# Recurrent, attention and feed-forward layers ending in a product-key expert layer

A Trainium2 kernel in raw Bass, and a series of changes to it. Each change is traced through the code, then its result is given.

Weight chunks stream by DMA into the four-slot buffer ring; TensorE multiplies them into psD and ScalarE evacuates the results, ordered by `s_w`, `s_chunk` and `s_dev`. In the last layer, peer, VectorE picks 16 experts per head for 16 groups (two 128-token halves, eight heads), and Pool gathers 16 rows of `expert_down` and 16 of `expert_up` per token and group into the GROW buffers, one semaphore of `s_gb` per buffer. VectorE dots the down rows with XTOK and adds the even up rows into ACC and ACB, while TensorE adds the odd up rows through DIAG into psY and psN for the first half and psB for the second. There residual also adds H2 through an identity product, last merges the sums, and root supplies the final norm. The counters `s_usev` and `s_uset` tell Pool when a GROW buffer may be refilled.

## The inputs

The reference program's inputs, by name, type and shape:

~~~text
x: float32 [1, 256, 1024]
meta_tokens: float32 [16, 1024]
g_mix_pre: float32 [1, 1024]
w_in: float32 [1, 1024, 6160]
w_gate_up: float32 [1, 16, 512]
b_gate: float32 [1, 512]
gla_norm_g: float32 [1, 4, 256]
w_o_gla: float32 [1, 1024, 1024]
a_re: float32 [1, 64, 64]
a_im: float32 [1, 64, 64]
log_step: float32 [1, 64]
b_re: float32 [1, 64, 64, 16]
b_im: float32 [1, 64, 64, 16]
c_re: float32 [1, 64, 16, 64]
c_im: float32 [1, 64, 16, 64]
d_skip: float32 [1, 1024]
w_glu: float32 [1, 1024, 2048]
b_glu: float32 [1, 2048]
w_out: float32 [1, 1024, 1024]
g_mix_post: float32 [1, 1024]
g_ffn_pre: float32 [1, 1024]
w_ff1: float32 [1, 1024, 4096]
w_ff2: float32 [1, 4096, 1024]
g_ffn_post: float32 [1, 1024]
mem_2: float32 [1, 256, 1024]
g_mix_2: float32 [1, 1024]
w_in_2: float32 [1, 1024, 2312]
conv_w_2: float32 [1, 4, 512]
conv_b_2: float32 [1, 512]
b_igate_2: float32 [1, 4]
b_fgate_2: float32 [1, 4]
g_mhead_2: float32 [1, 512]
sinks_2: float32 [1, 8]
w_out_2: float32 [1, 1024, 1024]
g_cross_2: float32 [1, 1024]
g_mem_2: float32 [1, 1024]
w_xq_2: float32 [1, 1024, 1024]
w_xk_2: float32 [1, 1024, 1024]
w_xv_2: float32 [1, 1024, 1024]
w_xo_2: float32 [1, 1024, 1024]
g_ffn_2: float32 [1, 1024]
w_pq_2: float32 [1, 1024, 2048]
sub_keys1_2: float32 [1, 128, 128]
sub_keys2_2: float32 [1, 128, 128]
expert_down_2: float32 [1, 16384, 1024]
expert_up_2: float32 [1, 16384, 1024]
g_final_2: float32 [1024]
~~~

## The kernel

This version passes the check below. Parts that the changes do not touch are left out, as marked.

~~~python
from contextlib import ExitStack
import numpy as np
import concourse.bass as bass
from concourse import mybir
F32 = mybir.dt.float32
I32 = mybir.dt.int32
U32 = mybir.dt.uint32
ALU = mybir.AluOpType
ACT = mybir.ActivationFunctionType
AX = mybir.AxisListType
P = 128
D = 1024
KT = D // P
EPS = 1e-6
SEQ, META = 256, 16
T1 = META + SEQ
T2 = SEQ
CW = 256
RING = 4
FF = 4 * D
GH, GDK, GDV, GCH = 4, 128, 256, 64
GSTART = [0] + [META + GCH * i for i in range(SEQ // GCH)]
TOK1 = [(0, META), (META, P), (META + P, P)]
SG, SN, SHG = 64, 64, 16
ST = SG * SN // P
SHALF = 8
MH, MQK, MV = 4, 64, 128
AH, AKV, ADH = 8, 2, 64
XH, XD = 4, 256
PH, PK, PTOP, PEXP = 8, 128, 16, 128 * 128
MQK_SCALE = MQK ** -0.5
MAGIC = 1.5 * 2.0 ** 23
NEG = -1.0e30
MAXNEG = -3.0e38
COLS = {}
# ... lines 36 to 42 left out
NCOLS = _n
STREAM = [("u", 4), ("qk", 4), ("r", 4), ("zg", 4), ("zs", 4), ("v", 4), ("w_glu", 8), ("w_o_gla", 4),
          ("w_out", 4), ("w_ff1", 16), ("w_ff2", 16),
          ("xk", 4), ("xv", 4), ("mqk_mo", 4), ("aq_mv", 4), ("w_out_2", 4), ("xq", 4), ("xo", 4), ("pq", 8)]
FIRST = {}
# ... lines 48 to 51 left out
NCHUNK = _n
# ... lines 53 to 63 left out
    def chunks(m):
        kk, n = m.shape
        return m.reshape(kk // D, KT, P, n // CW, CW).transpose(3, 0, 2, 1, 4).reshape(-1, P, KT * CW)
# ... lines 67 to 85 left out
    def cmat(m):
        o = np.zeros((2, SN, ST, 2, SHG), np.float32)
        for i in range(2):
            o[i, :, :, i, :] = m[:, i].transpose(2, 0, 1)
        return o.reshape(P, ST, 2 * SHG)
    def bmat(m):
        m = m.reshape(8, 4, 2, SN, SHG)
        o = np.zeros((4, 2, SHG, 8, 2, SN), np.float32)
        for i in range(2):
            o[:, i, :, :, i, :] = m[:, :, i].transpose(1, 3, 0, 2)
        return o.reshape(P, 8, P)
# ... lines 97 to 108 left out
def build(nc, a):
    ctx = ExitStack()
    def sb(name, shape, dt=F32):
        return ctx.enter_context(nc.sbuf_tensor(name, shape, dt))
    def sem(name):
        return ctx.enter_context(nc.semaphore(name))
    ring = sb("ring", [P, RING, KT, CW])
    feat = sb("feat", [P, 10, 8, T1])
    H, XN, SQ, UU, YS, QK, RR, ZG, ZS, EX = (feat[:, i] for i in range(10))
    FFH = feat[:, 3:7].rearrange("p s k t -> p (s k) t")
    VT = sb("VT", [P, 3, D])
# ... lines 120 to 126 left out
    RT = sb("RT", [P, 2, T1])
# ... lines 128 to 132 left out
    def carve(shape):
        n = int(np.prod(shape))
        v = arena[:, at[0]:at[0] + n]
        at[0] += n
        assert at[0] <= 16384, at[0]
        if len(shape) == 2:
            v = v.rearrange("p (a b) -> p a b", a=shape[0])
        if len(shape) == 3:
            v = v.rearrange("p (a b c) -> p a b c", a=shape[0], b=shape[1])
        return v
    COS = carve([SHALF, T1])
    SIN = carve([SHALF, T1])
    BD = [carve([8, P]) for _ in range(2)]
    CM = [carve([ST, 2 * SHG]) for _ in range(3)]
    P1, P2, WW, ZZ, R1, R2 = ([carve([2, T1]) for _ in range(2)] for _ in range(6))
    s5_end = at[0]
    SEL = VT[:, 0].rearrange("p (q c) -> p q c", q=8)
    LT = carve([3, ST])
    at[0] = 0
    GA, GB, GC, GE, GF, GI, GK = (carve([GH, T1]) for _ in range(7))
    GS = carve([4, GH, GDV])
    KST = carve([3, GH, GDK])
    SCT = carve([3, GH, P])
    prm = RR[0:ST].rearrange("p k t -> p (k t)")
    psD = ctx.enter_context(nc.psum_tensor("psD", [P, 4, 512], F32))
    psB = ctx.enter_context(nc.psum_tensor("psB", [P, 2, 512], F32))
    psY = ctx.enter_context(nc.psum_tensor("psY", [P, 512], F32))
    psN = ctx.enter_context(nc.psum_tensor("psN", [P, 512], F32))
# ... lines 161 to 182 left out
    def counter(eng, s):
        n = [0]
        def link(ins):
            n[0] += 1
            ins.then_inc(s, 1)
            eng.wait_ge(s, n[0])
        return link
    def repeat(eng, n, body):
        if n == 1:
            body(0)
        else:
            with eng.Fori(0, n, 1) as it:
                body(it)
    def col(name, k, n=1):
        c = COLS[name][0] + k
        return cols[:, c:c + n]
    block = ctx.enter_context(nc.Block())
    def norm_act(i, x, ready, n, T, width=D):
        nc.scalar.wait_ge(ready, n)
        nc.scalar.activation(SQ[:, 4:8, 0:T], x[:, 4:8], ACT.Square).then_inc(s_sqa, 1)
        nc.scalar.wait_ge(s_ms, i + 1)
        nc.scalar.activation(RT[:, 0, 0:T], psN[:, 0:T], ACT.Sqrt, bias=epsc[:, 0:1],
                             scale=1.0 / width).then_inc(s_rt, 1)
    def norm_pe(i, T):
        nc.tensor.wait_ge(s_sqa, i + 1)
        nc.tensor.wait_ge(s_sqv, i + 1)
        for k in range(KT):
            mm = nc.tensor.matmul(psN[:, 0:T], ones[:, :], SQ[:, k, 0:T], start=(k == 0), stop=(k == KT - 1))
        mm.then_inc(s_ms, 1)
    def norm_dve(i, x, ready, n, T, gain, out, link):
# ... lines 213 to 219 left out
        ins.then_inc(s_xn, 1)
    def dense_pe(first, n, x, T, hook=None):
        def body(it):
            for j in range(RING):
                c = first + RING * it + j
                nc.tensor.wait_ge(s_w[j], (first // RING + it + 1) * 16)
                if first + j >= 2:
                    nc.tensor.wait_ge(s_dev, first + j - 1 + RING * it)
                for m in range(2):
                    for k in range(KT):
# ... lines 230 to 234 left out
        repeat(nc.tensor, n, body)
    def dense_act(first, n, T, out):
        def body(it):
            for j in range(RING):
                nc.scalar.wait_ge(s_chunk, first + j + 1 + RING * it)
                out(it, j, psD[:, 2 * (j % 2):2 * (j % 2) + 2, 0:T]).then_inc(s_dev, 1)
        repeat(nc.scalar, n, body)
    def region(i, n=P):
        return prm[:, i * P:i * P + n]
    def poly(out, x, coef, link):
        link(nc.vector.tensor_scalar(out, x, float(coef[-1]), None, ALU.mult))
        for c in coef[-2::-1]:
            link(nc.vector.scalar_tensor_tensor(out=out, in0=out, scalar=float(c), in1=x, op0=ALU.add, op1=ALU.mult))
# ... lines 248 to 258 left out
    FRI = prm[:, 14 * P:16 * P]
    FR, FI = FRI[:, 0:P], FRI[:, P:2 * P]
    LST, DT, D1, D2, D3 = (prm[:, 16 * P + 2 * i:16 * P + 2 * i + 2] for i in range(5))
    BR, BI = (s[:, 0:4].rearrange("p k t -> p (k t)")[:, 0:8 * P].rearrange("p (q n) -> p q n", q=8) for s in (ZG, ZS))
# ... lines 263 to 361 left out
    def s5_bu(j):
# ... lines 363 to 368 left out
        for c in range(2):
            mm = nc.tensor.matmul(psB[:, c, 0:T1], BD[c][32 * r:32 * r + 32, q, :], UU[32 * r:32 * r + 32, q],
                                  start=True, stop=True, tile_position=(32 * r, 0))
        mm.then_inc(s_bu, 1)
    def s5_y(j):
        q, r = j // 4, j % 4
        if j == 0:
            nc.tensor.wait_ge(s_cn, 1)
        if r == 0 and q:
            nc.tensor.wait_ge(s_ye, q)
        nc.tensor.wait_ge(s_r1, j + 1)
# ... lines 380 to 386 left out
    def bc(tab, j):
        return tab[:, j % SHALF].unsqueeze(1).to_broadcast([P, 2, T1])
    def s5_dve(link):
# ... lines 390 to 410 left out
        def skip(q):
            nc.vector.wait_ge(s_y, 4 * q + 4)
            nc.vector.scalar_tensor_tensor(out=YS[:, q], in0=UU[:, q], scalar=col("d_skip", q), in1=psY[:, 0:T1],
                                           op0=ALU.mult, op1=ALU.add).then_inc(s_ye, 1)
        for j in range(ST + 1):
            if j < ST:
                if j % SHALF == 0 and j:
                    scan(j - 1)
                    rotate_in(j)
# ... lines 420 to 423 left out
            else:
                scan(j - 1)
            if j >= 6 and (j - 6) % 4 == 0:
                skip((j - 6) // 4)
        skip(ST // 4 - 1)
    def s5_pool():
        def back(j):
            b = j % 2
            nc.gpsimd.wait_ge(s_scan, j + 1)
            if j >= 2:
                nc.gpsimd.wait_ge(s_y, j - 1)
            nc.gpsimd.tensor_tensor(R2[b], ZZ[b], bc(SIN, j), ALU.mult).then_inc(s_r2, 1)
        for j in range(ST):
            b = j % 2
            if j % SHALF == 0 and j:
                back(j - 1)
            nc.gpsimd.wait_ge(s_p12, j + 1)
# ... lines 441 to 447 left out
    LZ, LB = EX[:, 0:4], EX[:, 4:8]
    flat = lambda v: v.rearrange("p h t -> p (h t)")
    def gate_pe():
# ... lines 451 to 455 left out
        for h in range(GH):
            if h >= 2:
                nc.tensor.wait_ge(s_gzc, h - 1)
            (nc.tensor.matmul((psY, psN)[h % 2][:, 0:T1], wgu[:, h * P:(h + 1) * P], alow[:, :], start=True, stop=True)
             .then_inc(s_gz, 1))
    def gate_act(link):
# ... lines 462 to 471 left out
    def gate_dve(link):
        nc.vector.wait_ge(s_ls, 1)
        link(nc.vector.scalar_tensor_tensor(out=LZ, in0=LZ, scalar=0.0, in1=LB, op0=ALU.min, op1=ALU.subtract))
        link(nc.vector.tensor_tensor_scan(flat(LB), rmask[:, :], flat(LZ), 0.0, ALU.mult, ALU.add))
# ... lines 476 to 500 left out
    def gla_exp_act():
        nc.scalar.wait_ge(s_gd, 1)
        nc.scalar.activation(GC, GA, ACT.Exp, scale=inv)
        nc.scalar.activation(GE, LB, ACT.Exp, scale=inv)
        nc.scalar.activation(GB, GB, ACT.Exp, scale=inv)
        nc.scalar.activation(GA, GA, ACT.Exp, scale=-inv).then_inc(s_ge, 1)
    KTB = [psB[:, 0], psB[:, 1], psY]
    SCB = [psN, psB[:, 0], psB[:, 1]]
    def gla_pe_a():
        nc.tensor.wait_ge(s_gq, 1)
        nc.tensor.wait_ge(s_ye, 8)
        for g, (t0, n) in enumerate(TOK1):
            for h in range(GH):
                mm = nc.tensor.transpose(KTB[g][0:n, h * P:(h + 1) * P], GK[:, h, t0:t0 + n], ident[:, :])
            mm.then_inc(s_kt, 1)
        nc.tensor.wait_ge(s_gq, 2)
        for g, (t0, n) in enumerate(TOK1):
            if g:
                nc.tensor.wait_ge(s_ktc, g)
            for h in range(GH):
                mm = nc.tensor.matmul(SCB[g][0:n, h * P:h * P + n], GI[:, h, t0:t0 + n], GF[:, h, t0:t0 + n],
                                      start=True, stop=True)
            mm.then_inc(s_sc, 1)
        nc.tensor.wait_ge(s_dev, FIRST["v"] + 4)
# ... lines 525 to 527 left out
        for c, (g, r, n) in enumerate(rows):
            if c:
                nc.tensor.wait_ge(s_st, c)
            for h in range(GH):
                mm = nc.tensor.matmul(psB[:, h // 2, (h % 2) * GDV:(h % 2) * GDV + GDV],
                                      KST[r:r + n, g, h, :], VT[r:r + n, g, h * GDV:(h + 1) * GDV],
                                      start=True, stop=True, tile_position=(r, 0))
            mm.then_inc(s_u, 1)
    def gla_dve_a(link):
# ... lines 537 to 557 left out
    def gla_pe_b():
        for g, (t0, n) in enumerate(TOK1):
# ... lines 560 to 562 left out
            for h in range(GH):
                for m in range(2):
                    i = 2 * h + m
                    o = psB[:, i // 4, (i % 4) * P:(i % 4) * P + n]
                    vcol = h * GDV + m * P
                    mm = nc.tensor.matmul(o, VT[0:n, g, vcol:vcol + P], SCT[0:n, g, h, 0:n], start=True,
                                          stop=(g == 0), skip_group_check=True)
                    for half in range(2 if g else 0):
                        c = 2 * g - 1 + half
                        q = GC[:, h, GSTART[c]:GSTART[c] + GCH]
                        mm = nc.tensor.matmul(o[:, half * GCH:half * GCH + GCH], GS[:, c - 1, h, m * P:(m + 1) * P], q,
                                              start=False, stop=True, skip_group_check=True)
            mm.then_inc(s_o, 1)
    def gla_act_b():
# ... lines 577 to 580 left out
        nc.scalar.wait_ge(s_oc, 3)
        nc.scalar.activation(SQ[:, :, :], QK[:, :, :], ACT.Square).then_inc(s_oc, 1)
        for h in range(GH):
            nc.scalar.wait_ge(s_hms, h + 1)
            (nc.scalar.activation(GA[:, h], (psB[:, 0], psB[:, 1], psY, psN)[h][:, 0:T1], ACT.Sqrt,
                                  bias=epsc[:, 0:1], scale=1.0 / GDV).then_inc(s_hrt, 1))
    def gla_pe_norm():
        nc.tensor.wait_ge(s_oc, 4)
        for h in range(GH):
            for m in range(2):
                mm = nc.tensor.matmul((psB[:, 0], psB[:, 1], psY, psN)[h][:, 0:T1], ones[:, :], SQ[:, 2 * h + m],
                                      start=(m == 0), stop=(m == 1))
            mm.then_inc(s_hms, 1)
    def gla_dve_norm(link):
        nc.vector.wait_ge(s_hrt, 4)
        link(nc.vector.reciprocal(GB, GA))
        for k in range(8):
            ins = nc.vector.scalar_tensor_tensor(out=QK[:, k], in0=QK[:, k], scalar=col("gla_norm_g", k),
                                                 in1=GB[:, k // 2], op0=ALU.mult, op1=ALU.mult)
        link(ins)
        nc.vector.tensor_tensor(QK, QK, RR, ALU.mult).then_inc(s_og, 1)
# ... lines 602 to 610 left out
    def v1_act(j):
        nc.scalar.wait_ge(s_chunk, FIRST["v"] + j + 1)
        b = 2 * (j % 2)
        nc.scalar.activation(VT[:, 1:3, j * CW:(j + 1) * CW],
                             psD[:, b, :].rearrange("p (g n) -> p g n", g=2), ACT.Identity)
        nc.scalar.activation(VT[0:META, 0, j * CW:(j + 1) * CW], psD[0:META, b + 1, 0:CW],
                             ACT.Identity).then_inc(s_dev, 1)
    def chunk_pe(first, j, x, T):
        c = first + j
        nc.tensor.wait_ge(s_w[j % RING], (c // RING + 1) * 16)
        if c >= 2:
# ... lines 622 to 627 left out
    def evac(dst, func, base=0, T=T1):
        return lambda it, j, ps: nc.scalar.activation(dst[:, bass.ds(2 * j + 8 * it, 2), 0:T] if not isinstance(it, int)
                                                      else dst[:, 2 * j + 8 * it:2 * j + 8 * it + 2, 0:T], ps, func)
# ... lines 631 to 641 left out
    def ff2_pe(x, T):
        first = FIRST["w_ff2"]
        def body(it):
            for half in range(2):
                for kg in range(RING):
                    nc.tensor.wait_ge(s_w[kg], (first // RING + 1 + half + 2 * it) * 16)
                    if kg == 0:
                        nc.tensor.wait_ge(s_dev, first + (4 * (2 * it + half) - 4) if not isinstance(it, int)
                                          else first + max(4 * (2 * it + half) - 4, half - 1))
                    for m in range(2):
                        for k in range(KT):
                            mm = nc.tensor.matmul(psD[:, 2 * half + m, 0:T], ring[:, kg, k, m * P:(m + 1) * P],
                                                  x[:, KT * kg + k], start=(kg == 0 and k == 0),
                                                  stop=(kg == RING - 1 and k == KT - 1))
                    mm.then_inc(s_chunk, 1)
        body(0)
        body(1)
    def ff2_act(dst, T):
        for mg in range(4):
            nc.scalar.wait_ge(s_chunk, FIRST["w_ff2"] + 4 * mg + 4)
            (nc.scalar.activation(dst[:, 2 * mg:2 * mg + 2, 0:T], psD[:, 2 * (mg % 2):2 * (mg % 2) + 2, 0:T],
                                  ACT.Identity).then_inc(s_dev, 4))
    H2 = H[:, :, META:T1]
    XN2 = XN[:, :, 0:T2]
    MEM = EX[:, :, 0:T2]
    KX = UU[:, :, 0:T2]
    XV = YS.rearrange("p k t -> p (k t)")[:, 0:2 * D].rearrange("p (s n) -> p s n", s=2)
    MQKP = QK[:, 0:4, :]
    MO = QK[:, 4:8, 0:T2]
    AQ = RR[:, 0:4, 0:T2]
    MVT = RR[:, 4:8].rearrange("p k t -> p (k t)")[:, 0:2 * 512].rearrange("p (s n) -> p s n", s=2)
    CAT = ZS[:, :, 0:T2]
    QX = EX[:, :, 0:T2]
    OX = QK[:, :, 0:T2]
    DEL = ZG[:, :, 0:T2]
    at[0] = 0
    WKV = carve([KT, CW])
    AK = carve([T2])
    AV = carve([2, P])
    MQK = carve([4, T2])
    NEGC = carve([P])
    MASK3 = carve([3, P])
    ROWS = carve([5, T2])
    SELH = carve([MH, P])
    ACOL = carve([2, MH])
    EXPM = carve([MH, T2])
    DTE = carve([MH, 3 * P])
    PTM = carve([MH, 3 * P])
    HM = carve([MH, T2])
    RH = carve([MH, T2])
    SB = carve([AH, 3 * P])
    at_swa = at[0]
    MX, NMX, SUM, ESK = (carve([2, AH]) for _ in range(4))
    at[0] = 0
    XP = carve([XH, 2, T2])
    XPT = carve([XH, 2, T2])
    XMX, XNM, XSM, XRC = (carve([XH, 2]) for _ in range(4))
    at[0] = 0
    QH = feat[:, 3:5].rearrange("p s k t -> p (s k) t")[:, :, 0:T2]
    SCO = feat[:, 5:7].rearrange("p s k t -> p (s k t)")[:, 0:4096].rearrange("p (t x n) -> p t x n", t=2, x=16)
    XTOK, ACC = (feat[:, i].rearrange("p k t -> p (k t)")[:, 0:2 * D].rearrange("p (t d) -> p t d", t=2)
                       for i in (7, 9))
    SKT = carve([2, PK])
    VAL = carve([2, PTOP])
    IDX = carve([2, PTOP]).bitcast(U32)
    IDF = carve([2, PTOP])
    CS = carve([PTOP, PTOP])
    OH = carve([2, PTOP, PTOP])
    TV = carve([2, PH, PTOP])
    POS = carve([1, PTOP]).bitcast(U32)
    PA = carve([2, PTOP]).bitcast(U32)
    PAF = carve([2, PTOP])
    SELK = carve([2, PTOP])
    EID = carve([2, PH * PTOP]).bitcast(U32)
    IOTA = carve([PTOP])
    IOI = carve([PTOP]).bitcast(I32)
    GT = carve([2, PH, PTOP])
    GM = carve([2 * PH])
    AD = carve([2, PH * PTOP])
    DIAG = carve([PTOP // 2, P])
    COEF = carve([2, PH * PTOP])
    ACB = carve([D])
    GFIN = carve([D])
    FS = carve([2, 4])
    GROW = [carve([D]) for _ in range(9)] + [VT[:, i] for i in range(3)]
    GROW += [feat[:, s].rearrange("p k t -> p (k t)")[:, i * D:(i + 1) * D] for s in (2, 8) for i in range(2)]
    NB = len(GROW)
    (s_mem, s_kv, s_c2, s_if, s_ifl, s_conv, s_silu, s_mrow, s_acol, s_acs, s_rb, s_em, s_dt, s_de, s_ms2, s_pt,
     s_num, s_hm, s_hsq, s_hs, s_hr, s_cat, s_akv, s_aks, s_ws, s_wsb, s_wmx, s_wex, s_wpn, s_wt, s_wtc, s_wo_,
     s_woc) = (sem(n) for n in (
         "s_mem", "s_kv", "s_c2", "s_if", "s_ifl", "s_conv", "s_silu", "s_mrow", "s_acol", "s_acs", "s_rb", "s_em",
         "s_dt", "s_de", "s_ms2", "s_pt", "s_num", "s_hm", "s_hsq", "s_hs", "s_hr", "s_cat", "s_akv", "s_aks",
         "s_ws", "s_wsb", "s_wmx", "s_wex", "s_wpn", "s_wt", "s_wtc", "s_wo_", "s_woc"))
    def tok_pe(first, j, x):
        c = first + j
        nc.tensor.wait_ge(s_w[c % RING], (c // RING + 1) * 16)
        nc.tensor.wait_ge(s_dev, c - 1)
        for g in range(2):
            for k in range(KT):
                mm = nc.tensor.matmul(psD[:, 2 * (c % 2) + g, 0:CW], x[:, k, g * P:(g + 1) * P], ring[:, c % RING, k, :],
                                      start=(k == 0), stop=(k == KT - 1))
        mm.then_inc(s_chunk, 1)
    def tok_act(first, j, dst):
        c = first + j
        nc.scalar.wait_ge(s_chunk, c + 1)
        (nc.scalar.activation(dst, psD[:, 2 * (c % 2):2 * (c % 2) + 2, 0:CW], ACT.Identity).then_inc(s_dev, 1))
    def pair_act(first, j, dst, func=ACT.Identity):
        c = first + j
        nc.scalar.wait_ge(s_chunk, c + 1)
        (nc.scalar.activation(dst, psD[:, 2 * (c % 2):2 * (c % 2) + 2, 0:T2], func).then_inc(s_dev, 1))
# ... lines 752 to 802 left out
    RB = [psB[:, 0], psB[:, 1], psY[:, :], psN[:, :]]
    def mrows_pe():
        nc.tensor.wait_ge(s_mrow, 1)
        nc.tensor.wait_ge(s_ifl, 1)
        for s in range(2):
            mm = nc.tensor.transpose(psY[:, s * MH:(s + 1) * MH], ROWS[0:MH, 0, s * P:(s + 1) * P], ident[0:MH, 0:MH])
        mm.then_inc(s_acol, 1)
        nc.tensor.wait_ge(s_c2, 1)
        nc.tensor.wait_ge(s_aks, 1)
        nc.tensor.wait_ge(s_acs, 1)
        for h in range(MH):
            (nc.tensor.matmul(RB[h][:, :], SELH[0:MH, h, :], ROWS[0:MH, 1:3].rearrange("p a t -> p (a t)"),
                              start=True, stop=True).then_inc(s_rb, 1))
    def mdecay_act():
        for h in range(MH):
            nc.scalar.wait_ge(s_dt, h + 1)
            nc.scalar.activation(EXPM[:, h], RB[h][:, T2:2 * T2], ACT.Exp, scale=-1.0)
            nc.scalar.activation(DTE[:, h, P:2 * P], RB[h][:, P:2 * P], ACT.Exp, bias=ACOL[:, 0, h:h + 1])
            v = DTE[:, h].rearrange("p (a t) -> p a t", a=3)[:, 0:3:2]
            nc.scalar.activation(v, v, ACT.Exp).then_inc(s_de, 1)
    def mdecay_dve():
        nc.vector.wait_ge(s_c2, 1)
        for h in range(MH):
            nc.vector.wait_ge(s_rb, h + 1)
            for s in range(2):
                ins = nc.vector.scalar_tensor_tensor(out=DTE[:, h, 2 * s * P:2 * s * P + P], in0=RB[h][:, s * P:(s + 1) * P],
                                                     scalar=ACOL[:, s, h:h + 1], in1=NEGC, op0=ALU.add, op1=ALU.add)
            ins.then_inc(s_dt, 1)
    def mscore_pe():
        nc.tensor.wait_ge(s_silu, 1)
        nc.tensor.wait_ge(s_de, MH)
        for h in range(MH):
            r = 64 * (h % 2)
            q, k = MQK[r:r + 64, h // 2], MQK[r:r + 64, 2 + h // 2]
            nc.tensor.matmul(RB[h][:, 0:T2], k[:, 0:P], q, start=True, stop=True, tile_position=(r, 0))
            (nc.tensor.matmul(RB[h][:, T2:T2 + P], k[:, P:T2], q[:, P:T2], start=True, stop=True, tile_position=(r, 0))
             .then_inc(s_ms2, 1))
    def mprod_dve():
        for h in range(MH):
            nc.vector.wait_ge(s_ms2, h + 1)
            nc.vector.wait_ge(s_de, h + 1)
            (nc.vector.scalar_tensor_tensor(out=PTM[:, h], in0=RB[h][:, 0:3 * P], scalar=float(MQK_SCALE), in1=DTE[:, h],
                                            op0=ALU.mult, op1=ALU.mult).then_inc(s_pt, 1))
    def mnum_pe():
        nc.tensor.wait_ge(s_dev, FIRST["aq_mv"] + 4)
        for h in range(MH):
            nc.tensor.wait_ge(s_pt, h + 1)
            for i in range(2):
                w = [MVT[:, s, h * P:(h + 1) * P] if i == 0 else ones[:, :] for s in range(2)]
                o = i * T2
                nc.tensor.matmul(RB[h][:, o:o + T2], w[0], PTM[:, h, 0:T2], start=True, stop=False,
                                 skip_group_check=True)
                mm = nc.tensor.matmul(RB[h][:, o + P:o + T2], w[1], PTM[:, h, T2:T2 + P], start=False, stop=True,
                                      skip_group_check=True)
            mm.then_inc(s_num, 1)
    def mout_dve(link):
        for h in range(MH):
            nc.vector.wait_ge(s_num, h + 1)
            link(nc.vector.scalar_tensor_tensor(out=RH[:, h], in0=RB[h][:, T2:2 * T2], scalar=-1.0, in1=EXPM[:, h],
                                                op0=ALU.mult, op1=ALU.max))
            link(nc.vector.tensor_tensor(RH[:, h], RB[h][:, T2:2 * T2], RH[:, h], ALU.max))
            link(nc.vector.reciprocal(RH[:, h], RH[:, h]))
            nc.vector.tensor_tensor(HM[:, h], RB[h][:, 0:T2], RH[:, h], ALU.mult).then_inc(s_hm, 1)
    def mnorm_act():
        nc.scalar.wait_ge(s_hm, MH)
        nc.scalar.activation(SQ[:, 0:MH, 0:T2], HM[:, :, :], ACT.Square).then_inc(s_hsq, 1)
        nc.scalar.wait_ge(s_hs, 1)
        (nc.scalar.activation(RH[:, :, :], psB[:, :, :].rearrange("p b (h t) -> p (b h) t", h=2), ACT.Sqrt,
                              bias=epsc[:, 0:1], scale=1.0 / MV).then_inc(s_hr, 1))
    def mnorm_pe():
        nc.tensor.wait_ge(s_hsq, 1)
        for h in range(MH):
            mm = nc.tensor.matmul(psB[:, h // 2, (h % 2) * T2:(h % 2) * T2 + T2], ones[:, :], SQ[:, h, 0:T2],
                                  start=True, stop=True)
        mm.then_inc(s_hs, 1)
    def mnorm_dve(link):
# ... lines 879 to 885 left out
    WB = [psD[:, i] for i in range(4)]
    def wscore_pe():
        nc.tensor.wait_ge(s_dev, FIRST["aq_mv"] + 4)
        nc.tensor.wait_ge(s_aks, 1)
        for i in range(AH):
# ... lines 891 to 893 left out
            q, k, o = AQ[r:r + 64, i // 2], AK[r:r + 64], WB[i % 4]
            nc.tensor.matmul(o[:, 0:P], q[:, 0:P], k[:, 0:P], start=True, stop=True, tile_position=(r, 0))
            (nc.tensor.matmul(o[:, P:3 * P], q[:, P:T2], k[:, 0:T2], start=True, stop=True, tile_position=(r, 0))
             .then_inc(s_ws, 1))
    def wsoft1_dve(link):
# ... lines 899 to 911 left out
    def wsoft2_dve(link):
        nc.vector.wait_ge(s_wex, 1)
        link(nc.vector.tensor_tensor(SUM[:, :, :], SUM[:, :, :], ESK[:, :, :], ALU.add))
        link(nc.vector.reciprocal(SUM[:, :, :], SUM[:, :, :]))
        nc.vector.tensor_tensor(SB[:, :, 0:P], SB[:, :, 0:P], SUM[:, 0].unsqueeze(2).to_broadcast([P, AH, P]), ALU.mult)
        (nc.vector.tensor_tensor(SB[:, :, P:3 * P], SB[:, :, P:3 * P], SUM[:, 1].unsqueeze(2).to_broadcast([P, AH, 2 * P]),
                                 ALU.mult).then_inc(s_wpn, 1))
    def wexp_act(link):
        nc.scalar.wait_ge(s_wmx, 1)
        for i in range(AH):
            nc.scalar.activation(SB[:, i, 0:P], SB[:, i, 0:P], ACT.Exp, bias=NMX[:, 0, i:i + 1],
                                 accum_out=SUM[:, 0, i:i + 1])
            nc.scalar.activation(SB[:, i, P:3 * P], SB[:, i, P:3 * P], ACT.Exp, bias=NMX[:, 1, i:i + 1],
                                 accum_out=SUM[:, 1, i:i + 1])
        nc.scalar.wait_ge(s_wmx, 2)
        nc.scalar.activation(ESK[:, :, :], ESK[:, :, :], ACT.Exp).then_inc(s_wex, 1)
    WPT = [DTE, PTM]
    def wout_pe():
        def turn(i):
            if i >= 4:
                nc.tensor.wait_ge(s_wtc, i - 3)
            for b, x in enumerate((0, 1, 2)):
                mm = nc.tensor.transpose(WB[i % 4][:, b * P:(b + 1) * P], SB[:, i, x * P:(x + 1) * P], ident[:, :])
            mm.then_inc(s_wt, 1)
        def product(i):
# ... lines 937 to 939 left out
            kv = slice(64 * (i % 2), 64 * (i % 2) + 64)
            nc.tensor.matmul(o[:, 0:T2], AV[:, 0, kv], p[:, 0:T2], start=True, stop=False, tile_position=(0, r),
                             skip_group_check=True)
            mm = nc.tensor.matmul(o[:, P:T2], AV[:, 1, kv], p[:, T2:3 * P], start=False, stop=True,
                                  tile_position=(0, r), skip_group_check=True)
            if i % 2:
                mm.then_inc(s_wo_, 1)
# ... lines 947 to 955 left out
    def wout_act():
        for i in range(AH):
            nc.scalar.wait_ge(s_wt, i + 1)
            nc.scalar.activation(WPT[i // 4][:, i % 4], WB[i % 4][:, 0:3 * P], ACT.Identity).then_inc(s_wtc, 1)
        for p in range(4):
            nc.scalar.wait_ge(s_wo_, p + 1)
            nc.scalar.activation(CAT[:, 4 + p], RB[p][:, 0:T2], ACT.Identity).then_inc(s_woc, 1)
    s_xs, s_xmx, s_xex, s_xpn, s_xt, s_xtc, s_xo, s_xoc = (sem(n) for n in (
        "s_xs", "s_xmx", "s_xex", "s_xpn", "s_xt", "s_xtc", "s_xo", "s_xoc"))
    def cross_pe():
# ... lines 966 to 972 left out
        for h in range(XH):
            nc.tensor.wait_ge(s_xpn, h + 1)
            for t in range(2):
                for s in range(2):
                    mm = nc.tensor.transpose(WB[h][:, s * T2 + t * P:s * T2 + t * P + P],
                                             XP[:, h, t, s * P:(s + 1) * P], ident[:, :])
            mm.then_inc(s_xt, 1)
        for h in range(XH):
# ... lines 981 to 1001 left out
    def cross_act():
        sc = float(XD) ** -0.5
        for h in range(XH):
            nc.scalar.wait_ge(s_xmx, h + 1)
            for t in range(2):
                ins = nc.scalar.activation(XP[:, h, t], RB[h][:, t * T2:(t + 1) * T2], ACT.Exp, bias=XNM[:, h, t:t + 1],
                                           scale=sc, accum_out=XSM[:, h, t:t + 1])
            ins.then_inc(s_xex, 1)
        for h in range(XH):
            nc.scalar.wait_ge(s_xo, h + 1)
            (nc.scalar.activation(OX[:, 2 * h:2 * h + 2], RB[h][:, :].rearrange("p (m t) -> p m t", m=2), ACT.Identity)
             .then_inc(s_xoc, 1))
    (s_sk, s_ps, s_psc, s_tt, s_ttc, s_eid, s_gate, s_io, s_gel, s_coef, s_usev, s_uset, s_diag, s_fin, s_fsq, s_frt) = (
        sem(n) for n in (
            "s_sk", "s_ps", "s_psc", "s_tt", "s_ttc", "s_eid", "s_gate", "s_io", "s_gel", "s_coef", "s_usev",
            "s_uset", "s_diag", "s_fin", "s_fsq", "s_frt"))
    s_gb = [sem(f"s_gb{j}") for j in range(NB)]
    HALF = PTOP // 2
    PERV = PTOP + HALF
    ROWS_ = 2 * PTOP
    FILLS = ROWS_ // NB
    FREE = HALF
    def used(g, i):
        if i < PTOP:
            return s_usev, PERV * g + i + 1
        if i % 2 == 0:
            return s_usev, PERV * g + PTOP + (i - PTOP) // 2 + 1
        return s_uset, FREE + HALF * g + (i - PTOP) // 2 + 1
    def peer_pe():
        sums = ((psY, psN), (psB[:, 0], psB[:, 1]))
        def queries(h):
            chunk_pe(FIRST["pq"], h, XN2, T2)
            if h < 2:
                for half in range(2):
                    if h:
                        nc.tensor.wait_ge(s_ttc, half + 1)
                    for k in range(4):
                        mm = nc.tensor.transpose((psY, psN)[half][:, k * P:(k + 1) * P],
                                                 XN2[:, 4 * half + k, h * P:(h + 1) * P], ident[:, :])
                    mm.then_inc(s_tt, 1)
            if h >= 2:
                nc.tensor.wait_ge(s_psc, h - 1)
            nc.tensor.wait_ge(s_dev, FIRST["pq"] + h + 1)
            for t in range(2):
                for x in range(2):
                    mm = nc.tensor.matmul(psB[:, h % 2, (2 * t + x) * PK:(2 * t + x + 1) * PK],
                                          QH[:, 2 * h + x, t * P:(t + 1) * P], SKT[:, x], start=True, stop=True)
            mm.then_inc(s_ps, 1)
        def residual(t):
            for half in range(2):
                for k in range(4):
                    nc.tensor.matmul(sums[t][half][:, k * P:(k + 1) * P], H2[:, 4 * half + k, t * P:(t + 1) * P],
                                     ident[:, :], start=False, stop=True, skip_group_check=True)
        def weigh(t, g, first=False):
            for k in range(HALF):
                row = (PTOP + 2 * k + 1) % NB
                nc.tensor.wait_ge(s_gb[row], 16 * FILLS * g + 16 * ((PTOP + 2 * k + 1) // NB + 1))
                nc.tensor.wait_ge(s_diag, HALF * g + (k + 1))
                for half in range(2):
                    mm = nc.tensor.matmul(sums[t][half][:, 0:512], DIAG[:, k], GROW[row][:, 512 * half:512 * half + 512],
                                          start=(first and k == 0), stop=True, skip_group_check=True)
                mm.then_inc(s_uset, 1)
        nc.tensor.wait_ge(s_sk, 48)
        for h in range(6):
            queries(h)
            if h == 0:
                nc.tensor.sem_inc(s_uset, FREE)
        nc.tensor.wait_ge(s_ttc, 4)
        weigh(0, 0, first=True)
        residual(0)
        queries(6)
        queries(7)
        with nc.tensor.Fori(1, PH, 1) as g:
            weigh(0, g)
        nc.tensor.wait_ge(s_psc, PH)
        weigh(1, PH, first=True)
        residual(1)
        with nc.tensor.Fori(PH + 1, 2 * PH, 1) as g:
            weigh(1, g)
    def peer_act(link):
        for h in range(PH):
            pair_act(FIRST["pq"], h, QH[:, 2 * h:2 * h + 2])
            if h < 2:
                for half in range(2):
                    nc.scalar.wait_ge(s_tt, 2 * h + half + 1)
                    (nc.scalar.activation(XTOK[:, h, 512 * half:512 * half + 512], (psY, psN)[half][:, :], ACT.Identity)
                     .then_inc(s_ttc, 1))
            nc.scalar.wait_ge(s_ps, h + 1)
            (nc.scalar.activation(SCO[:, :, 2 * h:2 * h + 2], psB[:, h % 2].rearrange("p (t x n) -> p t x n", t=2, x=2),
                                  ACT.Identity).then_inc(s_psc, 1))
            if h == 5:
                coefficients(0)
        for g in range(1, 2 * PH):
            if g == PH:
                root(0)
            coefficients(g)
        root(1)
    def coefficients(g):
        t, h = g // PH, g % PH
        nc.scalar.wait_ge(s_eid, g + 1)
        nc.scalar.activation(GT[:, t, h], GT[:, t, h], ACT.Exp, accum_out=GM[:, g:g + 1])
        nc.scalar.wait_ge(s_usev, PERV * g + PTOP)
        v = AD[:, t, PTOP * h:PTOP * (h + 1)]
        nc.scalar.activation(v, v, ACT.Gelu).then_inc(s_gel, 1)
        nc.scalar.wait_ge(s_coef, g + 1)
        for k in range(HALF):
            c = PTOP * h + 2 * k + 1
            nc.scalar.wait_ge(s_uset, HALF * g + k + 1)
            nc.scalar.activation(DIAG[:, k], ident[:, :], ACT.Identity, scale=COEF[:, t, c:c + 1]).then_inc(s_diag, 1)
    def root(t):
        nc.scalar.wait_ge(s_fin, t + 1)
        nc.scalar.activation(XTOK[:, t], ACC[:, t], ACT.Square, accum_out=FS[:, t, 0:1]).then_inc(s_fsq, 1)
        nc.scalar.wait_ge(s_fsq, t + 1)
        (nc.scalar.activation(FS[:, t, 1:2], FS[:, t, 0:1], ACT.Sqrt, bias=epsc[:, 0:1], scale=1.0 / D)
         .then_inc(s_frt, 1))
    def top16(vals, idx, src, n, link):
        v = nc.vector
        for r in range(n):
            ins = v.max(vals[:, r, 0:8], src[:, r])
        link(ins)
        for r in range(n):
            v.max_index(idx[:, r, 0:8], vals[:, r, 0:8], src[:, r])
        for r in range(n):
            ins = v.match_replace(src[:, r], vals[:, r, 0:8], src[:, r], MAXNEG)
        link(ins)
        for r in range(n):
            ins = v.max(vals[:, r, 8:16], src[:, r])
        link(ins)
        for r in range(n):
            ins = v.max_index(idx[:, r, 8:16], vals[:, r, 8:16], src[:, r])
        link(ins)
    def route_dve(t, h, link):
# ... lines 1134 to 1147 left out
        wide = [P, 2 * PTOP, PTOP]
        if t == 0 and h == 0:
            nc.vector.wait_ge(s_io, 2)
        link(tt(oh, PAF.rearrange("p c k -> p (c k)").unsqueeze(2).to_broadcast(wide),
# ... lines 1152 to 1155 left out
                                        in1=SELK[:, 1], op0=ALU.mult, op1=ALU.add).then_inc(s_eid, 1))
    def gathers_pool():
        for g in range(2 * PH):
            t, h = g // PH, g % PH
            nc.gpsimd.wait_ge(s_eid, g + 1)
            for i in range(ROWS_):
                table = a["expert_down"] if i < PTOP else a["expert_up"]
                if g or i >= NB:
                    nc.gpsimd.wait_ge(*(used(g, i - NB) if i >= NB else used(g - 1, i - NB + ROWS_)))
                c = h * PTOP + i % PTOP
                (nc.gpsimd.indirect_dma_start(GROW[i % NB], None, table,
                                              bass.IndirectOffsetOnAxis(ap=EID[:, t, c:c + 1], axis=0))
                 .then_inc(s_gb[i % NB], 16))
    def down_dve(g):
        t, h = g // PH, g % PH
        for i in range(PTOP):
            row = GROW[i % NB]
            c = PTOP * h + i
            nc.vector.wait_ge(s_gb[i % NB], 16 * (FILLS * g + i // NB + 1))
            (nc.vector.tensor_tensor_reduce(row, row, XTOK[:, t], 1.0, 0.0, ALU.mult, ALU.add, AD[:, t, c:c + 1])
             .then_inc(s_usev, 1))
    def coef_dve(g, link):
        t, h = g // PH, g % PH
        nc.vector.wait_ge(s_gel, g + 1)
        link(nc.vector.reciprocal(GM[:, g:g + 1], GM[:, g:g + 1]))
        c = slice(PTOP * h, PTOP * (h + 1))
        ins = nc.vector.scalar_tensor_tensor(out=COEF[:, t, c], in0=AD[:, t, c], scalar=GM[:, g:g + 1], in1=GT[:, t, h],
                                             op0=ALU.mult, op1=ALU.mult)
        ins.then_inc(s_coef, 1)
        nc.vector.wait_ge(s_coef, g + 1)
    def up_dve(g):
        t, h = g // PH, g % PH
        for k in range(HALF):
            i = PTOP + 2 * k
            acc = (ACC[:, t], ACB)[k % 2]
            c = PTOP * h + 2 * k
            nc.vector.wait_ge(s_gb[i % NB], 16 * (FILLS * g + i // NB + 1))
            if k >= 2:
                nc.vector.wait_ge(s_usev, PERV * g + PTOP + k - 1)
            (nc.vector.scalar_tensor_tensor(out=acc, in0=GROW[i % NB], scalar=COEF[:, t, c:c + 1], in1=acc,
                                            op0=ALU.mult, op1=ALU.add).then_inc(s_usev, 1))
    def peer_dve(link):
        dve = nc.vector
        def last(t):
            dve.wait_ge(s_usev, PERV * PH * (t + 1))
            link(dve.tensor_tensor(ACC[:, t], ACC[:, t], ACB, ALU.add))
            dve.wait_ge(s_uset, FREE + HALF * PH * (t + 1))
            for half, ps in enumerate((psY[:, :], psN[:, :]) if t == 0 else (psB[:, 0], psB[:, 1])):
                v = ACC[:, t, 512 * half:512 * half + 512]
                ins = dve.tensor_tensor(v, v, ps, ALU.add)
            ins.then_inc(s_fin, 1)
            dve.wait_ge(s_frt, t + 1)
            link(dve.reciprocal(FS[:, t, 2:3], FS[:, t, 1:2]))
            dve.wait_ge(s_sk, 48)
            dve.scalar_tensor_tensor(out=ACC[:, t], in0=ACC[:, t], scalar=FS[:, t, 2:3], in1=GFIN, op0=ALU.mult,
                                     op1=ALU.mult).then_inc(s_done, 1)
        for t in range(2):
            dve.memset(ACC[:, t], 0.0)
        route_dve(0, 0, link)
        for g in range(2 * PH):
            if g % PH == 0:
                link(dve.memset(ACB, 0.0))
                dve.wait_ge(s_ttc, 2 * (g // PH) + 2)
            down_dve(g)
            if g + 1 < 2 * PH:
                route_dve((g + 1) // PH, (g + 1) % PH, link)
            coef_dve(g, link)
            up_dve(g)
            if g % PH == PH - 1:
                last(g // PH)
    def residual_dve(y, gain, T, h, link, Z=ZG):
        for k in range(KT):
            ins = nc.vector.scalar_tensor_tensor(out=Z[:, k, 0:T], in0=y[:, k, 0:T], scalar=col(gain, k),
                                                 in1=RT[:, 1, 0:T], op0=ALU.mult, op1=ALU.mult)
        link(ins)
        nc.vector.tensor_tensor(h, h, Z[:, :, 0:T], ALU.add).then_inc(s_h, 1)
    def postnorm_dve(i, y, ready, n, T, gain, h, link):
        nc.vector.wait_ge(ready, n)
        nc.vector.tensor_tensor(SQ[:, 0:4, 0:T], y[:, 0:4], y[:, 0:4], ALU.mult).then_inc(s_sqv, 1)
        nc.vector.wait_ge(s_rt, i + 1)
        link(nc.vector.reciprocal(RT[:, 1, 0:T], RT[:, 0, 0:T]))
        residual_dve(y, gain, T, h, link)
    s_out = sem("s_out")
    def finish(sp):
        for t in range(2):
            sp.wait_ge(s_done, t + 1)
            sp.dma_start(a["out"][t * P:(t + 1) * P], ACC[:, t]).then_inc(s_out, 16)
        sp.wait_ge(s_out, 32)
    s_done = sem("s_done")
    @block.sync
    def _(sp):
# ... lines 1247 to 1249 left out
        def load(j, c):
            sp.dma_start(ring[:, j].rearrange("p k n -> p (k n)"),
                         w[bass.ds(c, 1)].rearrange("a p n -> p (a n)") if not isinstance(c, int) else w[c]
                         ).then_inc(s_w[j], 16)
        for j in range(RING):
            load(j, j)
        with sp.Fori(1, NCHUNK // RING, 1) as it:
            for j in range(RING):
                sp.wait_ge(s_chunk, RING * it + (j + 1 - RING))
# ... lines 1259 to 1261 left out
    def _(pool):
        g = nc.gpsimd
        n = [0]
        def link(ins):
            n[0] += 1
            ins.then_inc(s_p, 1)
            pool.wait_ge(s_p, n[0])
        g.memset(ones[:, :], 1.0)
        g.memset(epsc[:, :], EPS)
        g.memset(rmask[:, :], 1.0)
        g.memset(ident[:, :], 0.0)
        link(g.memset(SEL, 0.0))
        rm = rmask[:, :].rearrange("p (h t) -> p h t", h=GH)
        for t in GSTART:
            g.memset(rm[:, :, t:t + 1], 0.0)
        g.affine_select(out=ident[:, :], in_=ident[:, :], compare_op=ALU.not_equal, fill=1.0, base=0,
                        pattern=[[-1, P]], channel_multiplier=1)
        v = SEL[0:ST].rearrange("p q (r c) -> p q r c", r=4)
# ... lines 1280 to 1325 left out
        def link(ins):
            n[0] += 1
            ins.then_inc(s_a, 1)
            act.wait_ge(s_a, n[0])
# ... lines 1330 to 1393 left out
        def link(ins):
            n[0] += 1
            ins.then_inc(s_v, 1)
            dve.wait_ge(s_v, n[0])
# ... lines 1398 to 1415 left out
        def square(it):
            for j in range(RING):
                dve.wait_ge(s_dev, FIRST["w_ff1"] + 4 * it + (j + 1))
                v = FFH[:, bass.ds(8 * it + 2 * j, 2)]
                dve.tensor_tensor(v, v, v, ALU.mult).then_inc(s_ffh, 1)
# ... lines 1421 to 1520 left out
OUTS = None
def kernel(**inputs):
    import concourse.bacc as bacc
    from concourse.bass_utils import run_bass_kernel_spmd
    ins = layout({k: np.asarray(v) for k, v in inputs.items()})
    nc = bacc.Bacc("TRN2", target_bir_lowering=False, num_devices=1)
    args = {}
    for name, v in ins.items():
        args[name] = nc.dram_tensor("in_" + name, v.shape, mybir.dt.from_np(v.dtype), kind="ExternalInput").ap()
    args["out"] = nc.dram_tensor("out_0", (SEQ, D), F32, kind="ExternalOutput").ap()
# ... lines 1531 to 1534 left out
~~~

## The check

Each version is built for the chip and then run in the instruction-level simulator with its race detector on. The run must end, and the outputs must be finite and agree with the reference within bounds. A version can fail by a data race (a PSUM bank conflict among them), a semaphore race, a deadlock, NaN or inf, wrong values, a read of memory that it has not written, or a refusal by the build. The simulator fills memory that was never written with NaN and refuses most reads of bytes that still belong to an earlier tile.

## Change 1, to the kernel above

~~~diff
--- before.py
+++ after.py
@@ -720,12 +720,12 @@
     AD = carve([2, PH * PTOP])
     DIAG = carve([PTOP // 2, P])
     COEF = carve([2, PH * PTOP])
+    JUNK = carve([2, D])
     ACB = carve([D])
     GFIN = carve([D])
     FS = carve([2, 4])
-    GROW = [carve([D]) for _ in range(9)] + [VT[:, i] for i in range(3)]
-    GROW += [feat[:, s].rearrange("p k t -> p (k t)")[:, i * D:(i + 1) * D] for s in (2, 8) for i in range(2)]
-    NB = len(GROW)
+    NB = 8
+    GROW = [carve([D]) for _ in range(NB - 3)] + [VT[:, i] for i in range(3)]
     (s_mem, s_kv, s_c2, s_if, s_ifl, s_conv, s_silu, s_mrow, s_acol, s_acs, s_rb, s_em, s_dt, s_de, s_ms2, s_pt,
      s_num, s_hm, s_hsq, s_hs, s_hr, s_cat, s_akv, s_aks, s_ws, s_wsb, s_wmx, s_wex, s_wpn, s_wt, s_wtc, s_wo_,
      s_woc) = (sem(n) for n in (
@@ -1019,7 +1019,6 @@
     HALF = PTOP // 2
     PERV = PTOP + HALF
     ROWS_ = 2 * PTOP
-    FILLS = ROWS_ // NB
     FREE = HALF
     def used(g, i):
         if i < PTOP:
@@ -1051,15 +1050,15 @@
             for half in range(2):
                 for k in range(4):
                     nc.tensor.matmul(sums[t][half][:, k * P:(k + 1) * P], H2[:, 4 * half + k, t * P:(t + 1) * P],
-                                     ident[:, :], start=False, stop=True, skip_group_check=True)
-        def weigh(t, g, first=False):
+                                     ident[:, :], start=True, stop=True)
+        def weigh(t, g):
             for k in range(HALF):
                 row = (PTOP + 2 * k + 1) % NB
-                nc.tensor.wait_ge(s_gb[row], 16 * FILLS * g + 16 * ((PTOP + 2 * k + 1) // NB + 1))
+                nc.tensor.wait_ge(s_gb[row], 64 * g + 16 * ((PTOP + 2 * k + 1) // NB + 1))
                 nc.tensor.wait_ge(s_diag, HALF * g + (k + 1))
                 for half in range(2):
                     mm = nc.tensor.matmul(sums[t][half][:, 0:512], DIAG[:, k], GROW[row][:, 512 * half:512 * half + 512],
-                                          start=(first and k == 0), stop=True, skip_group_check=True)
+                                          start=False, stop=True, skip_group_check=True)
                 mm.then_inc(s_uset, 1)
         nc.tensor.wait_ge(s_sk, 48)
         for h in range(6):
@@ -1067,16 +1066,15 @@
             if h == 0:
                 nc.tensor.sem_inc(s_uset, FREE)
         nc.tensor.wait_ge(s_ttc, 4)
-        weigh(0, 0, first=True)
         residual(0)
+        weigh(0, 0)
         queries(6)
         queries(7)
         with nc.tensor.Fori(1, PH, 1) as g:
             weigh(0, g)
         nc.tensor.wait_ge(s_psc, PH)
-        weigh(1, PH, first=True)
         residual(1)
-        with nc.tensor.Fori(PH + 1, 2 * PH, 1) as g:
+        with nc.tensor.Fori(PH, 2 * PH, 1) as g:
             weigh(1, g)
     def peer_act(link):
         for h in range(PH):
@@ -1110,7 +1108,7 @@
             nc.scalar.activation(DIAG[:, k], ident[:, :], ACT.Identity, scale=COEF[:, t, c:c + 1]).then_inc(s_diag, 1)
     def root(t):
         nc.scalar.wait_ge(s_fin, t + 1)
-        nc.scalar.activation(XTOK[:, t], ACC[:, t], ACT.Square, accum_out=FS[:, t, 0:1]).then_inc(s_fsq, 1)
+        nc.scalar.activation(JUNK[:, t], ACC[:, t], ACT.Square, accum_out=FS[:, t, 0:1]).then_inc(s_fsq, 1)
         nc.scalar.wait_ge(s_fsq, t + 1)
         (nc.scalar.activation(FS[:, t, 1:2], FS[:, t, 0:1], ACT.Sqrt, bias=epsc[:, 0:1], scale=1.0 / D)
          .then_inc(s_frt, 1))
@@ -1171,7 +1169,7 @@
         for i in range(PTOP):
             row = GROW[i % NB]
             c = PTOP * h + i
-            nc.vector.wait_ge(s_gb[i % NB], 16 * (FILLS * g + i // NB + 1))
+            nc.vector.wait_ge(s_gb[i % NB], 16 * (4 * g + i // NB + 1))
             (nc.vector.tensor_tensor_reduce(row, row, XTOK[:, t], 1.0, 0.0, ALU.mult, ALU.add, AD[:, t, c:c + 1])
              .then_inc(s_usev, 1))
     def coef_dve(g, link):
@@ -1189,7 +1187,7 @@
             i = PTOP + 2 * k
             acc = (ACC[:, t], ACB)[k % 2]
             c = PTOP * h + 2 * k
-            nc.vector.wait_ge(s_gb[i % NB], 16 * (FILLS * g + i // NB + 1))
+            nc.vector.wait_ge(s_gb[i % NB], 16 * (4 * g + i // NB + 1))
             if k >= 2:
                 nc.vector.wait_ge(s_usev, PERV * g + PTOP + k - 1)
             (nc.vector.scalar_tensor_tensor(out=acc, in0=GROW[i % NB], scalar=COEF[:, t, c:c + 1], in1=acc,
~~~

The change shrinks the GROW ring to eight buffers, adds JUNK for the output of root, and has residual open each PSUM sum with start=True before weigh accumulates. Two things are to be checked: whether the `s_gb` thresholds match the fills of each GROW slot, and whether all four column blocks that residual writes in a bank keep their written bits until weigh adds to them.

Pool issues 32 rows per group in gathers_pool, row i into slot i % 8, so each slot gets 4 fills of 16 per group. Row i of group g is fill 4g + i // 8 + 1 of its slot. The waits use `16 * (4 * g + i // NB + 1)` and `64 * g + 16 * (...)`, which is that number times 16. The thresholds match.

In residual, each bank (psY, psN, then psB[:, 0] and psB[:, 1]) receives four 128-column blocks, now each with `start=True`. A bank is 512 fp32 columns. The Trainium skill's PSUM page says such a matmul clears the written bits of the whole 2 KiB bank over the quadrants it writes, here all four. Each block therefore clears its predecessors' bits while their data stay. After k = 3 only columns 384–511 are marked.

The first product of weigh then writes columns 0:512 with `start=False`: it adds in 384–511 and overwrites 0–383, and later products add to that. H2 is lost from output columns 0–383 and 512–895 in both token halves, so last adds incomplete sums to ACC.

Verdict: it gives wrong values.

Result: the version gave wrong values.

~~~text
output 0 (1, 256, 1024): relative error 4.534e-01 (under 2e-2 is asked for); farthest at (0, 82, 96): -45.964561462402344 for 38.037654876708984
~~~

## Change 2, to the kernel above

~~~diff
--- before.py
+++ after.py
@@ -1059,7 +1059,7 @@
                 nc.tensor.wait_ge(s_diag, HALF * g + (k + 1))
                 for half in range(2):
                     mm = nc.tensor.matmul(sums[t][half][:, 0:512], DIAG[:, k], GROW[row][:, 512 * half:512 * half + 512],
-                                          start=(first and k == 0), stop=True, skip_group_check=True)
+                                          start=False, stop=True, skip_group_check=True)
                 mm.then_inc(s_uset, 1)
         nc.tensor.wait_ge(s_sk, 48)
         for h in range(6):
~~~

The change makes every weigh product use start=False, so the argument first no longer affects any matmul. Two things are to be checked: whether psY and psN hold nothing that the first product of weigh(0, 0, first=True) would add to, and whether the same is true of psB at weigh(1, PH, first=True), after the score products of queries.

For h < 2, queries transposes four 128-column blocks of XN2 into psY and psN. These are fp32, and the Trainium skill's PSUM page states that an fp32 transpose sets the written bits. Block k = 3 of queries(1) is written last in each bank, so columns 384–511 are marked and hold XN2. `nc.tensor.wait_ge(s_ttc, 4)` only orders ScalarE's read, which clears no bit. The first product of weigh(0, 0, first=True) adds to XN2 there.

In psB, queries(6) fills bank 0 and queries(7) bank 1, each with four 128-column score products using `start=True`. Each clears the bank's bits, so after the fourth, t = 1 and x = 1, columns 384–511 alone are marked and hold scores. `nc.tensor.wait_ge(s_psc, PH)` lets ScalarE finish reading and leaves bits and data.

With `start=False`, weigh(1, PH, first=True) overwrites columns 0–383 but adds to the scores in 384–511. Then last(1) adds both banks to ACC, so tokens 128–255 carry scores in output columns 384–511 and 896–1023. Tokens 0–127 carry XN2 in the same columns. Neither fault stops the run; both reach the output.

Verdict: it gives wrong values.

Result: the version gave wrong values.

~~~text
output 0 (1, 256, 1024): relative error 9.420e-01 (under 2e-2 is asked for); farthest at (0, 235, 409): -176.3575439453125 for 38.4315185546875
~~~

## Change 3, to the kernel above

~~~diff
--- before.py
+++ after.py
@@ -720,12 +720,12 @@
     AD = carve([2, PH * PTOP])
     DIAG = carve([PTOP // 2, P])
     COEF = carve([2, PH * PTOP])
+    JUNK = carve([2, D])
     ACB = carve([D])
     GFIN = carve([D])
     FS = carve([2, 4])
-    GROW = [carve([D]) for _ in range(9)] + [VT[:, i] for i in range(3)]
-    GROW += [feat[:, s].rearrange("p k t -> p (k t)")[:, i * D:(i + 1) * D] for s in (2, 8) for i in range(2)]
-    NB = len(GROW)
+    NB = 8
+    GROW = [carve([D]) for _ in range(NB - 3)] + [VT[:, i] for i in range(3)]
     (s_mem, s_kv, s_c2, s_if, s_ifl, s_conv, s_silu, s_mrow, s_acol, s_acs, s_rb, s_em, s_dt, s_de, s_ms2, s_pt,
      s_num, s_hm, s_hsq, s_hs, s_hr, s_cat, s_akv, s_aks, s_ws, s_wsb, s_wmx, s_wex, s_wpn, s_wt, s_wtc, s_wo_,
      s_woc) = (sem(n) for n in (
@@ -1019,7 +1019,6 @@
     HALF = PTOP // 2
     PERV = PTOP + HALF
     ROWS_ = 2 * PTOP
-    FILLS = ROWS_ // NB
     FREE = HALF
     def used(g, i):
         if i < PTOP:
@@ -1055,7 +1054,7 @@
         def weigh(t, g, first=False):
             for k in range(HALF):
                 row = (PTOP + 2 * k + 1) % NB
-                nc.tensor.wait_ge(s_gb[row], 16 * FILLS * g + 16 * ((PTOP + 2 * k + 1) // NB + 1))
+                nc.tensor.wait_ge(s_gb[row], 64 * g + 16 * ((PTOP + 2 * k + 1) // NB + 1))
                 nc.tensor.wait_ge(s_diag, HALF * g + (k + 1))
                 for half in range(2):
                     mm = nc.tensor.matmul(sums[t][half][:, 0:512], DIAG[:, k], GROW[row][:, 512 * half:512 * half + 512],
@@ -1110,7 +1109,7 @@
             nc.scalar.activation(DIAG[:, k], ident[:, :], ACT.Identity, scale=COEF[:, t, c:c + 1]).then_inc(s_diag, 1)
     def root(t):
         nc.scalar.wait_ge(s_fin, t + 1)
-        nc.scalar.activation(XTOK[:, t], ACC[:, t], ACT.Square, accum_out=FS[:, t, 0:1]).then_inc(s_fsq, 1)
+        nc.scalar.activation(JUNK[:, t], ACC[:, t], ACT.Square, accum_out=FS[:, t, 0:1]).then_inc(s_fsq, 1)
         nc.scalar.wait_ge(s_fsq, t + 1)
         (nc.scalar.activation(FS[:, t, 1:2], FS[:, t, 0:1], ACT.Sqrt, bias=epsc[:, 0:1], scale=1.0 / D)
          .then_inc(s_frt, 1))
@@ -1171,7 +1170,7 @@
         for i in range(PTOP):
             row = GROW[i % NB]
             c = PTOP * h + i
-            nc.vector.wait_ge(s_gb[i % NB], 16 * (FILLS * g + i // NB + 1))
+            nc.vector.wait_ge(s_gb[i % NB], 16 * (4 * g + i // NB + 1))
             (nc.vector.tensor_tensor_reduce(row, row, XTOK[:, t], 1.0, 0.0, ALU.mult, ALU.add, AD[:, t, c:c + 1])
              .then_inc(s_usev, 1))
     def coef_dve(g, link):
@@ -1189,7 +1188,7 @@
             i = PTOP + 2 * k
             acc = (ACC[:, t], ACB)[k % 2]
             c = PTOP * h + 2 * k
-            nc.vector.wait_ge(s_gb[i % NB], 16 * (FILLS * g + i // NB + 1))
+            nc.vector.wait_ge(s_gb[i % NB], 16 * (4 * g + i // NB + 1))
             if k >= 2:
                 nc.vector.wait_ge(s_usev, PERV * g + PTOP + k - 1)
             (nc.vector.scalar_tensor_tensor(out=acc, in0=GROW[i % NB], scalar=COEF[:, t, c:c + 1], in1=acc,
~~~

The change cuts the GROW ring to eight buffers, replaces FILLS with literal fill counts, and sends the squares in root to a new buffer JUNK. Two things are to be checked: whether used names the last reader of each GROW slot before gathers_pool refills it, and whether the literals 64 and 4 in the `s_gb` waits equal the fills of each slot per group.

Row i lies in slot i % 8, so its predecessor is row i - 8, or row 24 + i of the previous group when i < 8. gathers_pool passes exactly these to used. Per group `s_usev` rises by 16 in down_dve and 8 in up_dve, which is PERV = 24. A down row is released at 24g + i + 1, an even up row at 24g + 16 + k + 1. An odd up row is read by product k of weigh, whose second half raises `s_uset` to 8 + 8g + k + 1, with FREE = 8 added beforehand. used returns these counts, VectorE's queue is strict FIFO and matmuls complete in program order, so each slot's reader has finished before the refill.

ROWS_ = 32 over NB = 8 is 4 fills per slot and group, each worth 16, so a group adds 64. In weigh, rows 17–23 ask for fill 3 and rows 25–31 for fill 4. down_dve and up_dve ask for 4g + i // 8 + 1. A slot has one gather in flight, so each threshold means its own row.

JUNK takes 2048 columns; the carves end at 12808, under 16384, and JUNK overlaps no other carve of this layer.

Verdict: it passes the check.

Result: the version passed the check.

## Change 4, on top of change 3

~~~diff
--- before.py
+++ after.py
@@ -720,7 +720,6 @@
     AD = carve([2, PH * PTOP])
     DIAG = carve([PTOP // 2, P])
     COEF = carve([2, PH * PTOP])
-    JUNK = carve([2, D])
     ACB = carve([D])
     GFIN = carve([D])
     FS = carve([2, 4])
@@ -1019,6 +1018,7 @@
     HALF = PTOP // 2
     PERV = PTOP + HALF
     ROWS_ = 2 * PTOP
+    FILLS = ROWS_ // NB
     FREE = HALF
     def used(g, i):
         if i < PTOP:
@@ -1109,7 +1109,7 @@
             nc.scalar.activation(DIAG[:, k], ident[:, :], ACT.Identity, scale=COEF[:, t, c:c + 1]).then_inc(s_diag, 1)
     def root(t):
         nc.scalar.wait_ge(s_fin, t + 1)
-        nc.scalar.activation(JUNK[:, t], ACC[:, t], ACT.Square, accum_out=FS[:, t, 0:1]).then_inc(s_fsq, 1)
+        nc.scalar.activation(XTOK[:, t], ACC[:, t], ACT.Square, accum_out=FS[:, t, 0:1]).then_inc(s_fsq, 1)
         nc.scalar.wait_ge(s_fsq, t + 1)
         (nc.scalar.activation(FS[:, t, 1:2], FS[:, t, 0:1], ACT.Sqrt, bias=epsc[:, 0:1], scale=1.0 / D)
          .then_inc(s_frt, 1))
~~~

The change removes JUNK, has root write its squares over XTOK, and defines FILLS again without using it. Two things are to be checked: whether every read of XTOK[:, t] by down_dve has finished before root(t) writes there, and whether ACB, GFIN, FS and the carved GROW rows, now lower in arena, stay clear of bytes still in use.

down_dve(g) reads XTOK[:, t] in 16 `tensor_tensor_reduce` instructions, each raising `s_usev`. With 8 raises from up_dve, eight groups give PERV * PH = 192. last(t) waits for 192 * (t + 1) before its adds, the last of which raises `s_fin`, and root(t) starts with `nc.scalar.wait_ge(s_fin, t + 1)`. All 128 reads of that half are complete before the squares land. Groups 8 to 15 read XTOK[:, 1], which root(0) does not touch, and root(1) follows last(1), which waits for 384.

COEF ends at column 3584 of arena. The carves now give ACB 3584–4607, GFIN 4608–5631, FS 5632–5639 and five GROW rows 5640–10759, disjoint from each other and under the 16384 of the assert. The cross-attention carves end at 4128, below GFIN, so of these only ACB shares bytes with them. The kernel printed at the top, which the check accepts, places ACB, GFIN and FS at these same columns, with the same instructions touching them, and nine rows from 5640 on; these five are its first five. FILLS is 32 // 8 = 4 and no line reads it.

Verdict: it passes the check.

Result: the version passed the check.
